# A change to a kernel

A Trainium2 kernel in raw Bass. Each change is traced through the code before it is run; then its result is given, and at the end why.

## The inputs

From the reference program:

~~~python
D_MODEL = 1024
BATCH = 1
SEQ = 512
DEPTH = 1
CHUNK = 64
EPS = 1e-6
FFN_DIM = 2816
GLA_HEADS = 4
GLA_DK = D_MODEL // 2
GLA_DV = D_MODEL
GLA_HK = GLA_DK // GLA_HEADS
GLA_HV = GLA_DV // GLA_HEADS
GLA_GK_RANK = 16
GLA_GATE_NORM = 16.0
SSM_D_INNER = 2 * D_MODEL
SSM_HEADDIM = 64
SSM_HEADS = SSM_D_INNER // SSM_HEADDIM
SSM_GROUPS = 8
SSM_HPG = SSM_HEADS // SSM_GROUPS
SSM_DSTATE = 128
SSM_CONV = 4
SSM_CONV_DIM = SSM_D_INNER + 2 * SSM_GROUPS * SSM_DSTATE
ATT_HEADS = 16
ATT_HD = D_MODEL // ATT_HEADS
ATT_W = ATT_HEADS * ATT_HD
ATT_LEFT_CHUNKS = 8
ATT_MAX_REL = 256
N_BRANCH = 3
IN_SIZES = (GLA_DK, GLA_DK, GLA_DV, GLA_DV, GLA_GK_RANK, SSM_D_INNER, SSM_CONV_DIM, SSM_HEADS, ATT_W, ATT_W, ATT_W, N_BRANCH * D_MODEL)
N_IN = sum(IN_SIZES)
kernel_name = 'hybrid_gla_ssd_chunkattn_macaron'
F32 = jnp.float32
~~~

The reference program's inputs, by name, type and shape:

~~~text
x: float32 [1, 512, 1024]
ffn1_norm: float32 [1, 1024]
ffn1_w_gate: float32 [1, 1024, 2816]
ffn1_w_up: float32 [1, 1024, 2816]
ffn1_w_down: float32 [1, 2816, 1024]
mix_norm: float32 [1, 1024]
w_in: float32 [1, 1024, 15408]
gla_w_gk: float32 [1, 16, 512]
gla_b_gk: float32 [1, 512]
gla_norm: float32 [1, 256]
ssm_conv_w: float32 [1, 4, 4096]
ssm_conv_b: float32 [1, 4096]
ssm_dt_bias: float32 [1, 32]
ssm_A_log: float32 [1, 32]
ssm_D: float32 [1, 32]
ssm_norm: float32 [1, 2048]
attn_rel_bias: float32 [1, 513, 16]
gate_bias: float32 [1, 3072]
w_branch_gla: float32 [1, 1024, 1024]
w_branch_ssm: float32 [1, 2048, 1024]
w_branch_attn: float32 [1, 1024, 1024]
w_out: float32 [1, 1024, 1024]
ffn2_norm: float32 [1, 1024]
ffn2_w_gate: float32 [1, 1024, 2816]
ffn2_w_up: float32 [1, 1024, 2816]
ffn2_w_down: float32 [1, 2816, 1024]
final_norm: float32 [1024]
~~~

## The kernel

This version passes the check below. Parts that the changes do not touch are left out, as marked.

~~~python
from contextlib import ExitStack
import numpy as np
import concourse.bass as bass
from concourse import mybir
F32 = mybir.dt.float32
F32R = mybir.dt.float32r
ALU = mybir.AluOpType
ACT = mybir.ActivationFunctionType
P = 128
T = 512
D = 1024
KT = D // P
FFN = 2816
FT = FFN // P
TT = T // P
# ... lines 16 to 18 left out
NG = 8
HPG = 4
HS = NG * HPG
# ... lines 22 to 35 left out
N_MERGE1 = N_SSM + 6 * NG
# ... lines 37 to 45 left out
W_MERGE1 = W_SSM + 6 * NG
# ... lines 47 to 52 left out
C_ALOG = C_GRP + 6 * NG
# ... lines 54 to 75 left out
ROUND = {
    "scalar": {
        "conv_begun": 4, "conv_tanh": 4, "x_copied": 1, "b_copied": 1, "decay_exp": 1, "z_tanh": 2,
        "ssm_squares": 4, "ssm_scaled_act": 2, "ssm_hi": 2,
        "gla_exp": 1, "gla_kt_copied": 1, "gla_r_tanh": 2, "gla_squares": 4, "gla_hi": 2,
        "att_qk_hi": 4, "att_p": 4, "att_pt_a": 4, "att_hi": 2,
# ... lines 82 to 93 stand in the diff
        "gla_a_done": 1, "gla_kt_turned": 1, "gla_u_done": 2, "gla_o_done": 1, "gla_turned": 1,
        "att_s": 2, "att_s_mid": 2, "att_turned": 4, "att_pv": 2,
    },
}
PER = {name: k for sems in ROUND.values() for name, k in sems.items()}
def after(name, r, j=0):
    return PER[name] * (r + 1) + j + 1
def last(name, r):
    return PER[name] * (r + 1) + PER[name] if not isinstance(r, int) or r >= 0 else PER[name]
def build(nc, a, out):
    ctx = ExitStack()
    with ctx:
        def sb(name, shape, dt=F32, stack=None):
            return (stack or ctx).enter_context(nc.sbuf_tensor(name, shape, dt))
        h = sb("h", [P, KT, T])
        r = ExitStack()
        UH = sb("UH", [P, KT, T], F32R, r)
        UL = sb("UL", [P, KT, T], F32R, r)
        r.close()
        r = ExitStack()
        GH = sb("GH", [P, KT, T], F32R, r)
# ... lines 115 to 122 stand in the diff
        WH01 = sb("WH01", [P, 2 * SLAB + TM_LATER], F32R)
        causal = sb("causal", [P, CH])
        half_gate_bias = sb("half_gate_bias", [P, 3 * KT])
        sb("gap0", [P, 112 - CH - 3 * KT])
# ... lines 127 to 132 left out
        ggrp = sb("ggrp", [P, 8])
# ... lines 134 to 143 left out
        late = ExitStack()
# ... lines 145 to 149 left out
        late.close()
# ... lines 151 to 153 left out
        early = ExitStack()
# ... lines 155 to 159 left out
        early.close()
        early = ExitStack()
        sb("first_gate", [P, T], F32, early)
        cum_rows = sb("cum_rows", [P, 2 * T], F32, early)
        early.close()
# ... lines 165 to 167 left out
        r = ExitStack()
        acc = sb("acc", [P, T], F32, r)
        sq = sb("sq", [P, 4, T], F32, r)
        HH = sb("HH", [P, FT, T], F32R, r)
        HL = sb("HL", [P, FT, T], F32R, r)
        hid = sb("hid", [P, RING, T], F32, r)
        r.close()
# ... lines 175 to 183 stand in the diff
        BT = sb("BT", [P, T], F32, w)
        CT = sb("CT", [P, T], F32, w)
        CV = sb("CV", [P, 2, T], F32, w)
        TH = sb("TH", [P, 2, T], F32, w)
        ZS = sb("ZS", [P, TT, 256], F32, w)
        prep = ExitStack()
        dtv = sb("dtv", [P, T], F32, prep)
        dtw = sb("dtw", [P, 6, P], F32, prep)
        prep.close()
        XDT = sb("XDT", [P, TT, 256], F32, w)
        XTE = sb("XTE", [P, TT, 256], F32, w)
        prep = ExitStack()
        un = sb("un", [P, KT, T], F32, prep)
        prep.close()
        XD = sb("XD", [P, TT, 256], F32, w)
        BK = sb("BK", [P, TT, P], F32, w)
        prep = ExitStack()
        cum_turned = sb("cum_turned", [P, P], F32, prep)
        prep.close()
# ... lines 203 to 206 left out
        Y = sb("Y", [P, TT, 256], F32, w)
# ... lines 208 to 211 left out
        w.close()
        r.close()
        r = ExitStack()
        w = ExitStack()
# ... lines 216 to 225 left out
        w.close()
# ... lines 227 to 229 left out
        w = ExitStack()
# ... lines 231 to 239 left out
        w.close()
        w = ExitStack()
# ... lines 242 to 248 left out
        w.close()
        w = ExitStack()
        MH = sb("MH", [P, KT, T], F32R, w)
        ML = sb("ML", [P, KT, T], F32R, w)
        w.close()
        r.close()
# ... lines 255 to 257 left out
        I34 = ctx.enter_context(nc.psum_tensor("I34", [P, 2 * T], F32))
        kept_rows = nc.dram_tensor("kept_rows", (2, TT * HS, CH), F32, kind="Internal").ap()
        sems = {}
        def sem(name):
            sems[name] = ctx.enter_context(nc.semaphore(name))
            return sems[name]
        slab_landed = [sem(f"slab_landed{s}") for s in range(RING)]
        split_hi, split_lo, slab_done = sem("split_hi"), sem("split_lo"), sem("slab_done")
        g_free = [sem(f"g_free{s}") for s in range(3)]
        gate_scaled, gate_ready, gate_rms, hid_ready, hh_ready, hl_ready = (
            sem("gate_scaled"), sem("gate_ready"), sem("gate_rms"), sem("hid_ready"), sem("hh_ready"), sem("hl_ready"))
        h_updated, squared, acc_updated = sem("h_updated"), sem("squared"), sem("acc_updated")
        acc_clear = sem("acc_clear")
        norm_sums, norm_var, norm_rstd, norm_bc = (
            sem("norm_sums"), sem("norm_var"), sem("norm_rstd"), sem("norm_bc"))
        ut_ready, uh_ready, ul_ready = sem("ut_ready"), sem("uh_ready"), sem("ul_ready")
        rms_ready, raw_taps, z_scaled, z_gated = (
            sem("rms_ready"), sem("raw_taps"), sem("z_scaled"), sem("z_gated"))
        x_landed = [sem(f"x_landed{m}") for m in range(KT)]
        first_landed, first_hi, first_lo, second_hi = (
# ... lines 278 to 284 stand in the diff
        dt_act, dt_dve, dt_pe = sem("dt_act"), sem("dt_dve"), sem("dt_pe")
        rows_turned, rows_copied, rows_kept, rows_landed, decay_bounded = (
            sem("rows_turned"), sem("rows_copied"), sem("rows_kept"), sem("rows_landed"), sem("decay_bounded"))
        gk_act, gk_dve, gk_pe, gk_pool = sem("gk_act"), sem("gk_dve"), sem("gk_pe"), sem("gk_pool")
        bias_landed = [sem(f"bias_landed{s}") for s in range(2)]
        bias_masked = sem("bias_masked")
        taps = sem("taps")
        for group in ROUND.values():
            for name in group:
                sem(name)
        def inc(ins, name):
            return ins.then_inc(sems[name], 1)
        HID0, GATE0, RES0 = 2, 1, 2
        def token_major(n):
            for base, rounds, places in ((N_SSM, NG, (4, 5)), (N_GLA, HG, (1, 2, 4, 5)), (N_ATT, NQ, (4, 5))):
# ... lines 300 to 305 left out
        def update(c):
            bank, k = c % 2, c // 2 % 2
            return (I01, I34)[c // 4][:, bank * T + k * 256:bank * T + (k + 1) * 256]
# ... lines 309 to 315 left out
        def head_psum(e, col, width):
            if col < 2 * T:
                return (I01, I34)[e][:, col:col + width]
# ... lines 319 to 321 left out
        def _(sp):
            slabs = a["slabs"]
            def load(n):
                sp.dma_start(RAW[:, n.slot:n.slot + 1, :],
                             slabs[bass.ds(n.value, 1)].rearrange("s p c -> p s c")
                             ).then_inc(slab_landed[n.slot], 16)
            sp.dma_start(cst[:, 0:C_CONV], a["cst"][:, 0:C_CONV]).then_inc(cst_landed, 16)
            cut = FIRST_PIECE * P
            sp.dma_start(RAW[:, 0, 0:cut], slabs[0, :, 0:cut]).then_inc(first_landed, 16)
            sp.dma_start(RAW[:, 0, cut:SLAB], slabs[0, :, cut:SLAB]).then_inc(slab_landed[0], 16)
            for m in range(X_BY_ACT, KT):
                sp.dma_start(h[:, m, :], a["x"][:, m, :]).then_inc(x_landed[m], 16)
            load(At(1))
            sp.wait_ge(x_landed[KT - 1], 16)
            load(At(2))
            sp.dma_start(cst[:, C_CONV:], a["cst"][:, C_CONV:]).then_inc(cst_rest, 16)
            sp.wait_ge(consts, N_CONSTS)
            for k in range(3):
                sp.dma_start(wgk_raw[32 * k:32 * k + 16, :], a["wgk"]).then_inc(wgk_landed, 16)
            def next_load(n):
                sp.wait_ge(split_lo, n.value - (RING - 1))
                load(n)
            def loads(begin, end):
# ... lines 345 to 347 left out
                with sp.Fori(whole, end // RING) as i:
                    for j in range(RING):
                        next_load(At(j, i, RING))
                for n in range(end // RING * RING, end):
# ... lines 352 to 361 stand in the diff
            next_load(At(ahead))
            move_y(0, (2, 3))
            with sp.Fori(0, NG - 2) as i:
# ... lines 365 to 369 left out
            loads(ahead + 6 * (NG - 2) + 1, N_SLABS)
            for m in range(0, KT, 2):
                sp.wait_ge(out_ready, m + 2)
                sp.dma_start(out[:, m:m + 2, HALVES[0]], h[:, m:m + 2, HALVES[0]]).then_inc(stored, 16)
            for m in range(1, KT, 2):
                sp.wait_ge(out_ready, KT + m + 1)
                sp.dma_start(out[:, m, HALVES[1]], h[:, m, HALVES[1]]).then_inc(stored, 16)
        @block.gpsimd
        def _(pool):
# ... lines 379 to 403 left out
                pool.wait_ge(norm_var, 4 + half_no)
                cols = slice(2 * half_no, 2 * half_no + 2)
                nc.gpsimd.tensor_tensor(rstd4[:, cols], var4[:, cols], minus_half[:, cols], ALU.pow).then_inc(norm_rstd, 1)
# ... lines 407 to 412 stand in the diff
                pool.wait_ge(sems["ssm_scaled_act"], last("ssm_scaled_act", g - 1))
                inc(nc.gpsimd.tensor_tensor(var4[:, 0:TT], ss4[:], four_eps[:], ALU.add), "ssm_var")
                pool.wait_ge(sems["ssm_var"], after("ssm_var", g))
                inc(nc.gpsimd.tensor_tensor(rstd4[:, 0:TT], var4[:, 0:TT], minus_half[:, 0:TT], ALU.pow), "ssm_rstd")
            def gla(hd):
                pool.wait_ge(sems["gla_var"], after("gla_var", hd))
                inc(nc.gpsimd.tensor_tensor(rstd4[:, 0:TT], var4[:, 0:TT], minus_half[:, 0:TT], ALU.pow), "gla_rstd")
            def ffn(f):
# ... lines 421 to 424 left out
                with pool.Fori(0, FT // 3) as i:
# ... lines 426 to 430 left out
            pool.wait_ge(wgk_split, 1)
            nc.gpsimd.tensor_tensor(WGK[32:64, :], wgk_raw[32:64, :], WGK[32:64, :].bitcast(F32),
                                    ALU.subtract).then_inc(wgk_split, 1)
# ... lines 434 to 443 stand in the diff
            for hd in range(HG - 1):
                gla(hd)
            k_last = At(W_GLA + 6 * (HG - 1) + 3)
# ... lines 447 to 455 left out
        def _(pe):
# ... lines 457 to 659 left out
            def ssm_turn(g):
                pe.wait_ge(sems["conv_done"], last("conv_done", g))
                pe.wait_ge(sems["ssm_y"], last("ssm_y", g - 1))
# ... lines 663 to 670 left out
            def ssm_cb_u(g):
# ... lines 672 to 683 left out
                pe.wait_ge(sems["ssm_y"], after("ssm_y", g - 1, 0))
# ... lines 685 to 695 left out
            def ssm_inter(g):
                pe.wait_ge(sems["ssm_chain"], last("ssm_chain", g))
                for c in range(NCH):
                    if c == NCH - 2:
                        pe.wait_ge(sems["m_ready"], after("m_ready", g))
# ... lines 701 to 730 left out
            def output_half(n, wn, half_no, thirds=range(3)):
# ... lines 732 to 735 left out
                ins = blocks(G[:, wn.slot, :], n, half_no * KT, half_no * KT + KT, SH, SL, half_no == 0,
# ... lines 737 to 769 left out
            def ssm_turn_back(g):
                turn_back(Y, I34, ("ssm_scaled", "ssm_scaled_act"), g, "ssm_turned")
# ... lines 772 to 774 left out
            with pe.Fori(1, NG - 1) as i:
# ... lines 776 to 778 left out
            g = NG - 1
# ... lines 780 to 782 left out
            pe.wait_ge(sems["ssm_lo"], last("ssm_lo", 3))
# ... lines 784 to 790 left out
            need_slab(n + 4)
            pe.wait_ge(sems["ssm_lo"], last("ssm_lo", NG - 2))
            output_part(n + 4, wn + 1, KT, 2 * KT - 2, SH, SL, False, False)
# ... lines 794 to 800 stand in the diff
                dst = (I01[:, 0:T], I01[:, T:], I34[:, 0:T], I34[:, T:])[hd]
                ins = mm(dst, WGK[:, hd * P:(hd + 1) * P], LR[:], start=True, stop=True)
            ins.then_inc(gk_pe, 1)
            output_part(n + 4, wn + 1, 2 * KT - 2, 2 * KT, SH, SL, False, True, KT - 2)
            output_part(n + 5, wn + 3, 2 * KT - 2, 2 * KT, SH, SL, False, True, KT - 2)
            with pe.Fori(0, 2) as i:
# ... lines 807 to 811 left out
            def gla_a(hd):
# ... lines 813 to 819 left out
                for j in range(TT):
                    ins = nc.tensor.transpose(I34[:, j * P:(j + 1) * P], KT_[:, j * P:(j + 1) * P], ident[:])
# ... lines 822 to 851 left out
            for hd in range(HG - 1):
                project(At(N_GLA + 6 * (hd + 1)), At(W_GLA + 6 * (hd + 1)), GLA_KINDS, {
                    0: lambda: gla_a(hd), 1: lambda: gla_u(hd), 4: lambda: gla_o(hd),
                    8: lambda: turn_back(GO, I34, ("gla_o_ready",), hd, "gla_turned")})
# ... lines 856 to 960 left out
        def _(act):
# ... lines 962 to 968 left out
            A = nc.scalar.activation
# ... lines 970 to 976 left out
            def raw_hi(m, stage):
# ... lines 978 to 982 left out
                A(UH[:, bass.ds(m, 1), :].rearrange("p a t -> p (a t)"), h[:, bass.ds(m, 1), :].rearrange("p a t -> p (a t)"),
                  ACT.Copy, scale=cst[:, bass.ds((C_N1, C_NM, C_N2)[k] + m, 1)]).then_inc(uh_ready, 1)
            def square(m, k, slot, wait=True):
# ... lines 986 to 990 left out
                A(sq[:, slot, :], h[:, bass.ds(m, 1), :].rearrange("p a t -> p (a t)"), ACT.Square).then_inc(squared, 1)
# ... lines 992 to 996 left out
            def ffn(f):
# ... lines 998 to 1000 left out
                def tile(ft, n, t, weights=True):
# ... lines 1002 to 1004 left out
                    A(hid[:, t, :], hid[:, t, :], ACT.Silu).then_inc(gate_ready, 1)
# ... lines 1006 to 1021 left out
                def down(m, n, t):
# ... lines 1023 to 1032 left out
                    if f and isinstance(m, int) and m == KT - 1:
                        act.wait_ge(acc_updated, 8 * 3 + m + 1)
                        for half_no in range(2):
                            act.wait_ge(h_updated, RES0 + 16 + KT + half_no)
                            cols = HALVES[half_no]
                            A(sq[:, t, cols], h[:, m, cols], ACT.Square).then_inc(squared, 1)
# ... lines 1039 to 1045 left out
            def dt_exp():
                act.wait_ge(cst_rest, 16)
                act.wait_ge(dt_dve, DT_ABS)
                A(dtw[:, 2, :], dtw[:, 1, :], ACT.Exp, scale=-1.0).then_inc(dt_act, 1)
                A(minus_a[:], cst[:, C_ALOG:C_ALOG + HS], ACT.Exp).then_inc(dt_act, 1)
# ... lines 1051 to 1062 left out
            def decays_bound(g):
                act.wait_ge(sems["seg_ready"], after("seg_ready", g))
                A(M[:], M[:], ACT.Relu, scale=-1.0).then_inc(decay_bounded, 1)
# ... lines 1066 to 1068 left out
            def decay_exps():
                act.wait_ge(dt_pe, 2)
                flat = SC[:].rearrange("p r h -> p (r h)")
                nc.scalar.copy(flat[:, 24 * HS:28 * HS], I34[:, 0:128]).then_inc(dt_act, 1)
                A(flat[:, 12 * HS:16 * HS], I34[:, 0:128], ACT.Exp).then_inc(dt_act, 1)
                A(flat[:, 8 * HS:12 * HS], I34[:, 128:256], ACT.Exp).then_inc(dt_act, 1)
                for odd, src in enumerate((I34[:, 256:384], I34[:, T:T + 128])):
                    A(SC[:, 16 + odd:24:2, :], src.rearrange("p (c h) -> p c h", h=HS), ACT.Exp).then_inc(dt_act, 1)
            def conv_begin(p, t, n, wn, weights=True):
# ... lines 1078 to 1083 left out
                act.wait_ge(sems["conv_done"], after("conv_done", p, t - 2))
# ... lines 1085 to 1104 left out
            def z_tanh(p, n, wn):
                act.wait_ge(slab_done, n.value + 2)
                act.wait_ge(sems["conv_done"], last("conv_done", p))
# ... lines 1108 to 1110 left out
            def ssm_copy_exp(g, n=None):
                act.wait_ge(sems["xb_turned"], after("xb_turned", g))
                act.wait_ge(sems["ssm_y"], last("ssm_y", g - 1))
                act.wait_ge(sems["group_norm"], after("group_norm", g))
                for rr in range(HPG):
                    ins = A(XD[:, :, rr * CH:(rr + 1) * CH],
                            I01[:].rearrange("p (j c) -> p j c", j=TT)[:, :, rr * CH:(rr + 1) * CH], ACT.Copy,
                            scale=ggrp[:, 2 + rr:3 + rr])
# ... lines 1119 to 1123 left out
            def squares(src, dump, dst, name, g, scale=1.0):
                for j in range(TT):
                    act.wait_ge(sems[name], after(name, g, j - 1))
                    inc(A(dump[:], src(j), ACT.Square, scale=scale, accum_out=dst[:, j:j + 1]), name)
            def ssm_squares(g):
                act.wait_ge(sems["ssm_y"], last("ssm_y", g))
                act.wait_ge(sems["ssm_chain"], last("ssm_chain", g))
                squares(lambda j: Y[:, j, :], ssm_dump, ss4, "ssm_squares", g, 1.0 / 16)
            def ssm_scale(g):
                act.wait_ge(sems["ssm_rstd"], last("ssm_rstd", g))
                for j in range(TT // 2):
                    inc(A(Y[:, j, :], Y[:, j, :], ACT.Copy, scale=rstd4[:, j:j + 1]), "ssm_scaled_act")
            def evict_hi(src, dstH, k0, scale, turned, g, name):
                act.wait_ge(sems[turned], last(turned, g))
                for f in range(2):
                    inc(A(dstH[:, bass.ds(k0 + f, 1), :].rearrange("p a t -> p (a t)"), src[:, f * T:(f + 1) * T],
                          ACT.Copy, scale=scale[f]), name)
            ssm_norm_cols = [ggrp[:, f:f + 1] for f in range(2)]
            gla_norm_cols = [cst[:, C_GN + f:C_GN + f + 1] for f in range(2)]
            def gate_tanh(wn, slot, n, col):
                act.wait_ge(slab_done, n.value + 1)
                A(gate_th[:, slot, :], G[:, wn.slot, :], ACT.Tanh, bias=half_gate_bias[:, bass.ds(col, 1)],
                  scale=0.5).then_inc(g_free[wn.slot], 1)
# ... lines 1147 to 1176 left out
            def ssm_first():
# ... lines 1178 to 1193 left out
                rows_load(0)
                raw_z(n + 4, wn + 4)
                conv_begin(1, 0, n + 6, wn + 6, False)
                ssm_copy_exp(0, n + 8)
                for s in range(2):
                    act.wait_ge(z_scaled, 2 * s + 2)
                    inc(A(Y[:, 2 * s:2 * s + 2, :], ZS[:, 2 * s:2 * s + 2, :], ACT.Tanh, scale=0.5), "z_tanh")
            def ssm_hi(g):
# ... lines 1202 to 1209 stand in the diff
                act.wait_ge(sems["ssm_turned"], last("ssm_turned", 0))
                for f in range(2):
                    inc(A(SH[:, 2 * NG - 2 + f, :], I34[:, f * T:(f + 1) * T], ACT.Copy, scale=ssm_norm_cols[f]), "ssm_hi")
            def ssm_round(p, n, wn, inner, not_last=True):
                first = isinstance(p, int) and p == 1
                for t in range(4):
                    if first and t == 0:
# ... lines 1217 to 1219 left out
                    if t == 0 and not first:
                        ssm_copy_exp(inner, n + 3)
                    if first and t == 1:
# ... lines 1223 to 1231 stand in the diff
                decays_bound(p)
                if not_last:
                    rows_load(p + 1)
# ... lines 1235 to 1239 left out
            with act.Fori(0, NG - 3) as i:
                ssm_round(i + 2, At(N_SSM + 12, i, 6), At(W_SSM + 12, i, 6), i + 1)
            ssm_round(NG - 1, At(N_SSM + 6 * (NG - 1)), At(W_SSM + 6 * (NG - 1)), NG - 2, False)
            g = NG - 1
            n, wn = At(N_MERGE1), At(W_MERGE1)
            gate_tanh(wn, 0, n, KT)
            hi(n + 3)
# ... lines 1247 to 1254 stand in the diff
            for s in (6, 7, 8):
                hi(n + s)
            act.preload_act_table_set("natural_log_exp_and_others")
            for hd in range(HG):
                act.wait_ge(gk_dve, 2 * (hd + 1))
                A(EX[:, hd, :], EX[:, hd, :], ACT.Exp, scale=-1.0).then_inc(gk_act, 1)
                act.wait_ge(gk_act, 2 * hd + 1)
                A(EX[:, hd, :], EX[:, hd, :], ACT.Ln, bias=1.0).then_inc(gk_act, 1)
# ... lines 1263 to 1271 left out
            def gla_exps(p):
                act.wait_ge(sems["gla_t"], last("gla_t", p))
                A(EX[:, 0, :], TB[:, 0, :], ACT.Exp, scale=1 / GATE_NORM)
                A(EX[:, 1, :], TB[:, 0, :], ACT.Exp, scale=-1 / GATE_NORM)
                A(EX[:, 2, :], BB[:, p, :], ACT.Exp, scale=1 / GATE_NORM)
                A(EX[:, 3, :], TB[:, 1, :], ACT.Exp, scale=1 / GATE_NORM)
                act.wait_ge(sems["gla_chain"], last("gla_chain", p - 1))
                b_last = BB[:, p, :].rearrange("p (c t) -> p c t", t=CH)[:, :, CH - 1]
                inc(A(EL[:], b_last, ACT.Exp, scale=1 / GATE_NORM), "gla_exp")
            def gla_proj(p, n, wn, inner):
# ... lines 1282 to 1285 left out
                if inner is not None:
                    act.wait_ge(sems["gla_kt_turned"], after("gla_kt_turned", inner))
                    inc(nc.scalar.copy(KK[:].rearrange("p j c -> p (j c)"), I34[:, 0:T]), "gla_kt_copied")
# ... lines 1289 to 1296 left out
                if inner is not None:
                    gla_squares(inner)
# ... lines 1299 to 1301 left out
                for s in range(2):
                    inc(A(GTH[:, s, :], G[:, (wn + 4 + s).slot, :], ACT.Tanh, scale=0.5), "gla_r_tanh")
                hi(n + 7)
                hi(n + 8)
                if inner is not None:
                    evict_hi(I34, GH, 2 * inner, gla_norm_cols, "gla_turned", inner, "gla_hi")
# ... lines 1308 to 1320 left out
            def att_out(q, t, n, wn):
# ... lines 1322 to 1324 left out
                inc(A((AQH, AKH)[kind][:, f, :], G[:, (wn + t).slot, :], ACT.Copy, scale=(ATT_SCALE, 1.0)[kind]),
# ... lines 1326 to 1365 left out
            def merge2_part(nt, kind, n, wn, ahead=True):
# ... lines 1367 to 1370 left out
                if kind == 3:
                    act.wait_ge(m_final, nt + 1)
                    A(MH[:, bass.ds(nt, 1), :].rearrange("p a t -> p (a t)"),
                      merged[:, bass.ds(nt, 1), :].rearrange("p a t -> p (a t)"), ACT.Copy,
                      scale=0.5).then_inc(mh_ready, 1)
# ... lines 1376 to 1418 left out
        def _(dve):
# ... lines 1420 to 1426 left out
            def tile_of(ap, k):
                return ap[:, bass.ds(k, 1), :].rearrange("p a t -> p (a t)")
            def lo(n):
# ... lines 1430 to 1432 left out
                V.tensor_tensor(slab(WL, n), RAW[:, n.slot, :], slab(WH, n).bitcast(F32),
                                ALU.subtract).then_inc(split_lo, 1)
# ... lines 1435 to 1441 left out
            def raw_lo(m, stage):
                dve.wait_ge(uh_ready, 8 * stage + m + 1)
                col = (C_N1, C_NM, None, C_N2)[stage]
                V.scalar_tensor_tensor(tile_of(UL, m), tile_of(h, m), cst[:, bass.ds(col + m, 1)],
                                       tile_of(UH, m).bitcast(F32), ALU.mult, ALU.subtract).then_inc(ul_ready, 1)
# ... lines 1447 to 1449 left out
            def take_rms(k):
                dve.wait_ge(norm_bc, k + 1)
                V.tensor_copy(rms[:], I34[:, 0:T]).then_inc(rms_ready, 1)
# ... lines 1453 to 1476 left out
            def ffn(f):
                n0, nd = (N_FFN1, N_DOWN1) if f == 0 else (N_FFN2, N_DOWN2)
                def tile(ft, n, t):
                    first = isinstance(ft, int) and ft == 0
# ... lines 1481 to 1499 left out
                    V.tensor_tensor(tile_of(HL, ft), hid[:, t, :], tile_of(HH, ft).bitcast(F32),
                                    ALU.subtract).then_inc(hl_ready, 1)
# ... lines 1502 to 1579 left out
            def norm_mixer():
# ... lines 1581 to 1583 left out
                def scaled_lo(m):
                    dve.wait_ge(uh_ready, 16 + m + 1)
                    V.tensor_tensor(NL[:, m, :], un[:, m, :], NH[:, m, :].bitcast(F32),
                                    ALU.subtract).then_inc(ul_ready, 1)
# ... lines 1588 to 1617 left out
                V.tensor_tensor(LR[64:LR_ROWS, :], dtv[64:LR_ROWS, :], LR[64:LR_ROWS, :].bitcast(F32),
                                ALU.subtract).then_inc(lr_ready, 1)
                for m in range(4, KT):
                    scaled_lo(m)
            def conv_consts(p):
                dve.wait_ge(sems["conv_begun"], last("conv_begun", p - 1))
                inc(V.tensor_scalar(gconv[:, 0:20], cst[:, bass.ds(C_CONV + 20 * p, 20)], 0.5, None, ALU.mult), "conv_const")
                dve.wait_ge(sems["conv_const"], after("conv_const", p))
            def group_scalars(g):
                inc(V.tensor_copy(gsc[:], SC[:, 0:24, bass.ds(HPG * g, HPG)]), "group_const")
                dve.wait_ge(sems["group_const"], after("group_const", g))
            def decay_logs(g):
                dve.wait_ge(rows_landed, 32 * (g + 1))
                dve.wait_ge(sems["intra_done"], last("intra_done", g - 1))
                inc(V.tensor_tensor(M[:], cum_rows[:].rearrange("p (j r t) -> p j r t", j=TT, t=CH),
                                    bc(SC[:, 24:28, bass.ds(HPG * g, HPG)], CH), ALU.subtract), "seg_ready")
            def group_norm(g):
                dve.wait_ge(sems["x_copied"], last("x_copied", g - 1))
                inc(V.tensor_copy(ggrp[:, 2:6], cst[:, bass.ds(C_GRP + 6 * g + 2, 4)]), "group_norm")
            def group_gain(g):
# ... lines 1638 to 1660 stand in the diff
            def conv_taps(p, t, n, wn, taps_back=(1, 2, 3)):
                raw = isinstance(p, int) and p == 0
                cv, src = CV[:, t % 2, :], raw_x(t) if raw else G[:, wn.slot, :]
                dve.wait_ge(sems["conv_begun"], after("conv_begun", p, t))
# ... lines 1665 to 1674 left out
            def conv_silu(p, t):
# ... lines 1676 to 1682 left out
                inc(V.scalar_tensor_tensor(dst, TH[:, t % 2, :], 1.0, CV[:, t % 2, :], ALU.add, ALU.mult), "conv_done")
# ... lines 1684 to 1704 left out
            def ssm_m(g):
                dve.wait_ge(sems["cb_masked"], after("cb_masked", g))
                dve.wait_ge(sems["decay_exp"], after("decay_exp", g))
                inc(V.tensor_tensor(M[:], M[:], CBM[:].unsqueeze(2).to_broadcast([P, TT, HPG, CH]), ALU.mult),
                    "m_ready")
            def ssm_chain(g):
# ... lines 1711 to 1713 left out
                for c in range(7):
                    u = update(c)
                    dve.wait_ge(sems["u_done"], after("u_done", g, 0 if c < 4 else 1))
                    if c == 0:
                        inc(V.tensor_copy(SS[:, 1, :], u), "ssm_chain")
                        k += 1
                    else:
                        dve.wait_ge(sems["ssm_chain"], after("ssm_chain", g, k - 1))
                        inc(V.tensor_tensor(heads(ST[:]), heads(SS[:, c, :]), bc(gsc[:, 16 + c, :], CH), ALU.mult),
                            "ssm_chain")
                        k += 1
                        dve.wait_ge(sems["ssm_chain"], after("ssm_chain", g, k - 1))
                        inc(V.tensor_tensor(SS[:, c + 1, :], ST[:], u, ALU.add), "ssm_chain")
                        k += 1
                assert k == PER["ssm_chain"]
            def ssm_y(g):
                dve.wait_ge(sems["inter_done"], after("inter_done", g))
                if not isinstance(g, int) or g > 0:
                    dve.wait_ge(y_blocks, g)
                yf = Y[:].rearrange("p j c -> p (j c)")
                inc(V.tensor_tensor(heads(yf), heads(I34[:]), rows(3), ALU.mult), "ssm_y")
                dve.wait_ge(sems["ssm_y"], after("ssm_y", g, 0))
                dve.wait_ge(sems["intra_done"], after("intra_done", g))
                inc(V.tensor_tensor(yf, yf, I01[:], ALU.add), "ssm_y")
                dve.wait_ge(sems["ssm_y"], after("ssm_y", g, 1))
                dve.wait_ge(sems["x_copied"], after("x_copied", g))
                inc(V.tensor_tensor(yf, yf, XD[:].rearrange("p j c -> p (j c)"), ALU.add), "ssm_y")
                dve.wait_ge(sems["ssm_y"], after("ssm_y", g, 2))
                inc(V.tensor_tensor(yf, yf, ZS[:].rearrange("p j c -> p (j c)"), ALU.mult), "ssm_y")
            def ssm_scale(g):
                dve.wait_ge(sems["ssm_rstd"], last("ssm_rstd", g))
                for j in range(TT // 2, TT):
                    inc(V.tensor_scalar(Y[:, j, :], Y[:, j, :], rstd4[:, j:j + 1], None, ALU.mult), "ssm_scaled")
            def evict_lo(src, dH, dL, k0, scale, hi_name, g, name):
                for f in range(2):
                    dve.wait_ge(sems[hi_name], after(hi_name, g, f))
                    inc(V.scalar_tensor_tensor(tile_of(dL, k0 + f), src[:, f * T:(f + 1) * T], scale[f],
                                               tile_of(dH, k0 + f).bitcast(F32), ALU.mult, ALU.subtract), name)
# ... lines 1752 to 1757 left out
            def merge2_part(nt, kind, n, wn, gate_wn):
# ... lines 1759 to 1765 left out
                if kind == 3:
                    dve.wait_ge(mh_ready, nt + 1)
                    V.scalar_tensor_tensor(tile_of(ML, nt), tile_of(merged, nt), 0.5, tile_of(MH, nt).bitcast(F32),
                                           ALU.mult, ALU.subtract).then_inc(ml_ready, 1)
# ... lines 1770 to 1780 left out
            V.tensor_tensor(slab(WL, At(0))[:, 0:cut], RAW[:, 0, 0:cut], slab(WH, At(0))[:, 0:cut].bitcast(F32),
                            ALU.subtract).then_inc(first_lo, 1)
            raw_lo(1, 0)
            dve.wait_ge(split_hi, 1)
            V.tensor_tensor(slab(WL, At(0))[:, cut:SLAB], RAW[:, 0, cut:SLAB], slab(WH, At(0))[:, cut:SLAB].bitcast(F32),
                            ALU.subtract).then_inc(split_lo, 1)
# ... lines 1787 to 1798 left out
            def ssm_first():
# ... lines 1800 to 1807 left out
                group_gain(0)
# ... lines 1809 to 1814 left out
            def first_z():
                for s in range(2):
                    z = ZS[:, 2 * s:2 * s + 2, :]
                    dve.wait_ge(sems["z_tanh"], after("z_tanh", 0, s))
                    V.scalar_tensor_tensor(z, Y[:, 2 * s:2 * s + 2, :], 1.0, z, ALU.add, ALU.mult).then_inc(z_gated, 1)
                dve.wait_ge(z_gated, 2)
            def ssm_round(p, n, wn, inner):
                first = isinstance(p, int)
                if not first:
                    conv_consts(p)
                    group_norm(inner)
                for t in range(4):
                    if t == 2 and first:
                        lo(n + 5)
                    if t == 1 and first:
                        ssm_cb(inner)
                        ssm_chain(inner)
                    if t or not first:
                        conv_taps(p, t, n + t, wn + t)
                    if t == 1 and first:
                        ssm_m(inner)
                    if t == 0 and not first:
                        ssm_x(inner)
                    if t != 2 or not first:
                        lo(n + t + 3)
                    if t == 1 and not first:
                        ssm_cb(inner)
                        ssm_chain(inner)
                        ssm_m(inner)
                    if t == 2 and first:
                        first_z()
                        ssm_y(inner)
                    conv_silu(p, t)
                    if t == 0 and first:
                        decay_logs(0)
                    if t == 2 and not first:
                        ssm_y(inner)
                if first:
                    ssm_scale(inner)
                decay_logs(p)
                if not first:
                    ssm_scale(inner)
                turn_y(inner)
                z_silu(p, wn + 4)
                lo(n + 7)
# ... lines 1860 to 1866 stand in the diff
            ssm_first()
            ssm_round(1, At(N_SSM + 6), At(W_SSM + 6), 0)
            with dve.Fori(0, NG - 2) as i:
# ... lines 1870 to 1872 left out
            g = NG - 1
# ... lines 1874 to 1877 left out
            ssm_cb(g)
            ssm_chain(g)
            ssm_m(g)
# ... lines 1881 to 1887 stand in the diff
            lo(n + 6)
            take_output(wn + 1, wn, n + 4, 0, 0)
            lo(n + 7)
# ... lines 1891 to 1893 left out
            for hd in range(HG):
                src = (I01[:, 0:T], I01[:, T:], I34[:, 0:T], I34[:, T:])[hd]
# ... lines 1896 to 1909 left out
            for hd in range(HG):
                dve.wait_ge(gk_act, 2 * hd + 2)
                V.scalar_tensor_tensor(TB[:, hd % 2, :], BB[:, hd, :], 0.0, EX[:, hd, :], ALU.min,
                                       ALU.subtract).then_inc(gk_dve, 1)
# ... lines 1914 to 1921 left out
            def gla_proj(p, n, wn, inner):
                dve.wait_ge(sems["gla_exp"], last("gla_exp", p - 1))
                b3 = chunks(BB[:, p, :])
                inc(V.tensor_tensor(chunks(TB[:, 0, :]), b3, bc(b3[:, :, CH // 2], CH), ALU.subtract), "gla_t")
                inc(V.tensor_tensor(chunks(TB[:, 1, :]), bc(b3[:, :, CH - 1], CH), b3, ALU.subtract), "gla_t")
                lo(n + 3)
                if inner is not None:
                    gla_a_chain(inner)
# ... lines 1930 to 1937 left out
                if inner is not None:
                    gla_out(inner)
# ... lines 1940 to 1952 left out
                if inner is not None:
                    evict_lo(I34, GH, GL, 2 * inner, gla_norm_cols, "gla_hi", inner, "gla_lo")
# ... lines 1955 to 1965 left out
            def gla_out(hd):
                dve.wait_ge(sems["gla_squares"], last("gla_squares", hd))
                inc(V.tensor_scalar(var4[:, 0:TT], gss4[:], 4.0 / 256, 4 * EPS, ALU.mult, ALU.add), "gla_var")
                dve.wait_ge(sems["gla_rstd"], last("gla_rstd", hd))
# ... lines 1970 to 1975 left out
            def att_score(q, f, e):
# ... lines 1977 to 1981 left out
                for i in (3, 2, 0, 1):
                    o, wd = P_OFF[i], (i + 1) * P
                    inc(V.tensor_tensor_reduce(out=PR[:, e, o:o + wd], in0=head_psum(e, o, wd), in1=bias[:, e, T - wd:T],
                                               scale=1.0, scalar=-3.0e38, op0=ALU.add, op1=ALU.max,
# ... lines 1986 to 2007 left out
            def att_qk_lo(q, t):
# ... lines 2009 to 2012 left out
                V.scalar_tensor_tensor((AQL, AKL)[kind][:, f, :], G[:, wn.slot, :], (ATT_SCALE, 1.0)[kind],
                                       (AQH, AKH)[kind][:, f, :].bitcast(F32), ALU.mult,
                                       ALU.subtract).then_inc(g_free[wn.slot], 1)
# ... lines 2016 to 2074 left out
def score_order():
    starts = []
    for e, tiles in enumerate(((3, 2, 1, 0), (1, 3, 2, 0))):
        at = 0
# ... lines 2079 to 2082 left out
    return tuple((e, i, which) for at, e, i, which in sorted(starts, key=lambda s: s[:2]))
# ... lines 2084 to 2099 left out
    return np.concatenate(parts, axis=1).reshape(-1, P, SLAB)
# ... lines 2101 to 2106 left out
    for at in (0, 32, 64):
# ... lines 2108 to 2171 left out
~~~

## The check

Each version is built for the chip and then run in the instruction-level simulator with its race detector on. The run must end, and the outputs must be finite and agree with the reference within bounds. A version can fail by a data race, a semaphore race, a deadlock, NaN or inf, wrong values, a read of memory that it has not written, or a refusal by the build. The simulator fills memory that was never written with NaN and refuses most reads of bytes that still belong to an earlier tile.

## Change 1, to the kernel above

~~~diff
--- before.py
+++ after.py
@@ -82,12 +82,12 @@
     },
     "vector": {
         "conv_const": 1, "group_const": 1, "group_norm": 1, "group_gain": 1, "seg_ready": 1, "xdt_ready": 1, "xte_ready": 1, "cb_masked": 1,
-        "m_ready": 1, "conv_done": 4, "ssm_chain": 13, "ssm_y": 4, "ssm_scaled": 2, "ssm_lo": 2,
+        "m_ready": 1, "conv_done": 4, "ssm_chain": 13, "ssm_y": 4, "ssm_scaled": 2,
         "gla_t": 2, "gla_qh": 1, "gla_qt": 1, "gla_kh": 1, "gla_a_masked": 1, "gla_chain": 7, "gla_var": 1,
         "gla_o_ready": 4, "gla_lo": 2,
         "att_scored": 16, "att_neg": 4, "att_recip": 4, "att_scaled": 16, "att_pt_b": 6, "att_lo": 2,
     },
-    "gpsimd": {"ssm_var": 1, "ssm_rstd": 1, "gla_rstd": 1},
+    "gpsimd": {"ssm_lo": 2, "ssm_var": 1, "ssm_rstd": 1, "gla_rstd": 1},
     "tensor": {
         "xb_turned": 1, "cb_done": 1, "u_done": 2, "intra_done": 1, "inter_done": 1,
         "ssm_turned": 1,
@@ -115,8 +115,8 @@
         GL = sb("GL", [P, KT, T], F32R, r)
         r.close()
         r = ExitStack()
-        sb("y_turned_at", [P, 2 * NG - 4, T], F32, r)
-        y_turned = sb("y_turned", [P, 2 * TT, P], F32, r)
+        y_turned = sb("y_turned", [P, 4, 2 * TT, 32], F32, r)
+        y_rows = sb("y_rows", [P, 4, 2 * TT, 32], F32, r)
         r.close()
         SH = sb("SH", [P, 2 * NG, T], F32R)
         RAW = sb("RAW", [P, RING, SLAB])
@@ -175,9 +175,6 @@
         NH = sb("NH", [P, KT, T], F32R)
         NL = sb("NL", [P, KT, T], F32R)
         r = ExitStack()
-        w = ExitStack()
-        SU = sb("SU", [P, 2 * NG, T], F32, w)
-        w.close()
         SL = sb("SL", [P, 2 * NG, T], F32R, r)
         w = ExitStack()
         XT = sb("XT", [P, 2, T], F32, w)
@@ -278,7 +275,7 @@
             sem("first_landed"), sem("first_hi"), sem("first_lo"), sem("second_hi"))
         cst_landed, cst_rest, wgk_landed, wgk_split, lr_split = (
             sem("cst_landed"), sem("cst_rest"), sem("wgk_landed"), sem("wgk_split"), sem("lr_split"))
-        y_blocks, y_moved = sem("y_blocks"), sem("y_moved")
+        y_blocks, y_moved, ssm_lo_end = sem("y_blocks"), sem("y_moved"), sem("ssm_lo_end")
         consts, half_bias, lr_ready = sem("consts"), sem("half_bias"), sem("lr_ready")
         m_sum, m_final, mh_ready, ml_ready = sem("m_sum"), sem("m_final"), sem("mh_ready"), sem("ml_ready")
         out_ready, stored, last_done = sem("out_ready"), sem("stored"), sem("last_done")
@@ -352,10 +349,11 @@
                     next_load(At(n))
             def move_y(g, parts):
                 sp.wait_ge(y_blocks, g + 1)
+                if parts[0] == 0 and (not isinstance(g, int) or g > 0):
+                    sp.wait_ge(sems["ssm_lo"], last("ssm_lo", g - 1))
                 for b in parts:
                     for q in range(4):
-                        sp.dma_start(SU[32 * q:32 * q + 32, bass.ds(2 * g, 2), :].rearrange("p f (j c) -> p (f j) c", c=P)[:, :, 32 * b:32 * b + 32],
-                                     y_turned[32 * b:32 * b + 32, :, 32 * q:32 * q + 32]).then_inc(y_moved, 16)
+                        sp.dma_start(y_rows[32 * q:32 * q + 32, b], y_turned[32 * b:32 * b + 32, q]).then_inc(y_moved, 16)
             ahead = N_SSM + 16
             loads(RING, ahead)
             move_y(0, (0, 1))
@@ -407,6 +405,16 @@
             def norm(k):
                 pool.wait_ge(norm_var, k + 1)
                 nc.gpsimd.tensor_tensor(rstd4[:, 0:TT], var4[:, 0:TT], minus_half[:, 0:TT], ALU.pow).then_inc(norm_rstd, 1)
+            def ssm_lo(g):
+                for f in range(2):
+                    pool.wait_ge(sems["ssm_hi"], after("ssm_hi", g, f))
+                    for j in range(TT):
+                        ins = nc.gpsimd.scalar_tensor_tensor(
+                            SL[:, bass.ds(2 * g + f, 1), j * P:(j + 1) * P].rearrange("p a (b c) -> p (a b) c", c=32),
+                            y_rows[:, :, TT * f + j, :], ggrp[:, f:f + 1],
+                            SH[:, bass.ds(2 * g + f, 1), j * P:(j + 1) * P].rearrange("p a (b c) -> p (a b) c", c=32).bitcast(F32),
+                            ALU.mult, ALU.subtract)
+                    inc(ins, "ssm_lo")
             def ssm(g):
                 pool.wait_ge(sems["ssm_squares"], last("ssm_squares", g))
                 pool.wait_ge(sems["ssm_scaled"], last("ssm_scaled", g - 1))
@@ -434,10 +442,11 @@
             pool.wait_ge(wgk_split, 2)
             ffn(0)
             norm(1)
-            with pool.Fori(0, NG - 1) as i:
+            ssm(0)
+            with pool.Fori(1, NG) as i:
+                ssm_lo(i - 1)
                 ssm(i)
-            ssm(NG - 1)
-            pool.wait_ge(sems["ssm_lo"], last("ssm_lo", NG - 1))
+            pool.wait_ge(ssm_lo_end, 2)
             nc.gpsimd.memset(RM[:], 1.0).then_inc(gk_pool, 1)
             pool.wait_ge(gk_pool, 1)
             nc.gpsimd.memset(RM[:].rearrange("p (c t) -> p c t", t=CH)[:, :, 0:1], 0.0).then_inc(gk_pool, 1)
@@ -794,7 +803,7 @@
             ssm_turn_back(g)
             need_slab(n + 5)
             output_part(n + 5, wn + 3, KT, 2 * KT - 2, SH, SL, False, False)
-            pe.wait_ge(sems["ssm_lo"], last("ssm_lo", NG - 1))
+            pe.wait_ge(ssm_lo_end, 2)
             pe.wait_ge(lr_ready, 1)
             pe.wait_ge(wgk_split, 2)
             for hd in range(HG):
@@ -1202,8 +1211,8 @@
                 act.wait_ge(sems["group_gain"], after("group_gain", g))
                 act.wait_ge(y_moved, 256 * (g + 1))
                 for f in range(2):
-                    inc(A(SH[:, bass.ds(2 * g + f, 1), :].rearrange("p a t -> p (a t)"),
-                          SU[:, bass.ds(2 * g + f, 1), :].rearrange("p a t -> p (a t)"),
+                    inc(A(SH[:, bass.ds(2 * g + f, 1), :].rearrange("p a (j b c) -> p (a j) b c", b=4, c=32),
+                          y_rows[:, :, TT * f:TT * f + TT, :].rearrange("p b j c -> p j b c"),
                           ACT.Copy, scale=ssm_norm_cols[f]), "ssm_hi")
             def ssm_hi_last():
                 act.wait_ge(sems["group_gain"], after("group_gain", NG - 1))
@@ -1223,9 +1232,9 @@
                         decays_bound(0)
                         rows_load(1)
                         decays(0)
+                    if t == 2 and not first:
+                        ssm_hi(inner - 1)
                     if t == 3:
-                        if not first:
-                            ssm_hi(inner - 1)
                         ssm_squares(inner)
                     conv_tanh(p, t, wn + t)
                 ssm_scale(inner)
@@ -1247,8 +1256,8 @@
             ssm_copy_exp(g)
             hi(n + 4)
             gate_tanh(wn + 2, 1, n + 2, KT + 1)
+            ssm_hi(g - 1)
             hi(n + 5)
-            ssm_hi(g - 1)
             ssm_squares(g)
             ssm_scale(g)
             ssm_hi_last()
@@ -1638,23 +1647,21 @@
                 dve.wait_ge(sems["ssm_hi"], last("ssm_hi", g - 1))
                 dve.wait_ge(sems["ssm_lo"], last("ssm_lo", g - 1))
                 inc(V.tensor_copy(ggrp[:, 0:2], cst[:, bass.ds(C_GRP + 6 * g, 2)]), "group_gain")
-            def ssm_lo(g):
-                dve.wait_ge(sems["group_gain"], after("group_gain", g))
-                dve.wait_ge(y_moved, 256 * (g + 1))
-                for f in range(2):
-                    dve.wait_ge(sems["ssm_hi"], after("ssm_hi", g, f))
-                    inc(V.scalar_tensor_tensor(tile_of(SL, 2 * g + f), tile_of(SU, 2 * g + f), ssm_norm_cols[f],
-                                               tile_of(SH, 2 * g + f).bitcast(F32), ALU.mult, ALU.subtract), "ssm_lo")
             def ssm_lo_last():
                 dve.wait_ge(sems["group_gain"], after("group_gain", NG - 1))
-                evict_lo(I34, SH, SL, 2 * NG - 2, ssm_norm_cols, "ssm_hi", NG - 1, "ssm_lo")
+                for f in range(2):
+                    dve.wait_ge(sems["ssm_hi"], after("ssm_hi", NG - 1, f))
+                    V.scalar_tensor_tensor(SL[:, 2 * NG - 2 + f, :], I34[:, f * T:(f + 1) * T], ssm_norm_cols[f],
+                                           SH[:, 2 * NG - 2 + f, :].bitcast(F32), ALU.mult,
+                                           ALU.subtract).then_inc(ssm_lo_end, 1)
             def turn_y(g):
                 dve.wait_ge(sems["ssm_scaled"], last("ssm_scaled", g))
                 dve.wait_ge(sems["ssm_scaled_act"], last("ssm_scaled_act", g))
                 if not isinstance(g, int) or g > 0:
                     dve.wait_ge(y_moved, 256 * g)
                 for f in range(2):
-                    ins = V.transpose(y_turned[:, TT * f:TT * f + TT, :], Y[:, :, f * P:(f + 1) * P])
+                    ins = V.transpose(y_turned[:, :, TT * f:TT * f + TT, :].rearrange("p q j c -> p j q c"),
+                                      Y[:, :, f * P:(f + 1) * P].rearrange("p j (q c) -> p j q c", c=32))
                 ins.then_inc(y_blocks, 1)
             taps_n = [0]
             taps_base = [0]
@@ -1860,7 +1867,6 @@
                 group_scalars(p)
                 lo(n + 8)
                 if not first:
-                    ssm_lo(inner - 1)
                     group_gain(inner)
             ssm_norm_cols = [ggrp[:, f:f + 1] for f in range(2)]
             gla_norm_cols = [cst[:, C_GN + f:C_GN + f + 1] for f in range(2)]
@@ -1881,7 +1887,6 @@
             lo(n + 4)
             ssm_y(g)
             lo(n + 5)
-            ssm_lo(g - 1)
             group_gain(g)
             ssm_scale(g)
             ssm_lo_last()
~~~

### Trace

1. Hunks in order, no judgement yet.
 - `ROUND`: `ssm_lo` (2 a round) moves from "vector" to "gpsimd".
 - Allocation: the spacer `y_turned_at` `[P, 2 * NG - 4, T]` goes. `y_turned` becomes `[P, 4, 2*TT, 32]`, and a new `y_rows` has the same shape; each is 4096 bytes a partition. Both stand on `r`, closed just before `SH`.
 - `SU` is removed, and the semaphore `ssm_lo_end` is added.
 - `move_y` writes `y_rows` and gains a wait on `ssm_lo`.
 - gpsimd gains `ssm_lo(g)`, called with `i - 1` before `ssm(i)`. Its wait before `RM` becomes `ssm_lo_end` at 2, and so does PE's.
 - Scalar: `ssm_hi` reads `y_rows` and moves to t == 2, and before `hi(n + 5)` in the tail.
 - Vector: `ssm_lo` goes, `ssm_lo_last` increments `ssm_lo_end`, and `turn_y` writes the new layout.

2. Counts of `ssm_lo`. `after` and `last` carry a base of PER, so round g ends at 2g + 4. The pool loop runs i = 1..7, thus `ssm_lo(0)` to `ssm_lo(6)`, reaching 16 = `last("ssm_lo", 6)`. Round 7 belongs to `ssm_lo_end`: two increments, waited at 2 by PE and pool. Who raises the base of PER is in left-out lines; the entry moved with the engine that now increments. The counts agree.

3. Index map of the move. Before, SU[32q+r, f, 128j+32b+c] came from old y_turned[32b+r, 4f+j, 32q+c]. Now y_rows[32q+r, b, 4f+j, c] comes from y_turned[32b+r, q, 4f+j, c], and `turn_y` writes block (j, q) to [q, 4f+j]. `ssm_hi` reads `p b j c -> p j b c` against an output split `(j b c)`, both [128, 4, 4, 32]. The pool form per j is [128, 4, 32] on all three tensors. The map is right. `y_moved` still rises by 4·4·16 = 256 a round.

4. Operands of the pool instruction. SL, y_rows, SH and `ggrp` are SBUF, so the Trainium skill's rule that GpSimd cannot touch PSUM is not offended. The last round, whose source is `I34` in PSUM, stays on the vector engine.

5. Does the pool see landed data and a current gain? `ssm_lo(g)` waits only on `ssm_hi`. Scalar's `ssm_hi(g)` waited on `group_gain` after g and on `y_moved` at 256(g+1) before it incremented, so both orders carry over.

6. Is there a cycle? `move_y(g, (0,1))` waits on `ssm_lo(g-1)`, which needs `ssm_hi(g-1)`, which needs `move_y(g-1)` and `group_gain(g-1)`; all lie one round back. `ssm_hi(g-1)` sits at t == 2 of the round with inner = g, ahead of `ssm_squares(g)`, matching the pool order `ssm_lo(i - 1)` then `ssm(i)`. No cycle shows.

7. Where do the new tiles lie? `h` comes first. UH and UL fill 32 KiB and close; GH and GL take the same start and close; then `y_turned` and `y_rows` stand on `r`, which closes. Then `SH = sb("SH", [P, 2 * NG, T], F32R)` takes that same start, with 16 tiles of 2048 bytes. The nested stacks reuse freed space, as the old SU over SL also did. So the spacer had a task: 12 tiles of 2 KiB put the old `y_turned` at 24..28 KiB, on SH[12] and SH[13], which only `ssm_hi(6)` writes, after the last move was waited for.

8. New placement: `y_turned` is bytes 0..4095, which is SH[0] and SH[1]. `y_rows` is bytes 4096..8191, which is SH[2] and SH[3]. In `y_rows` one b takes 8·32·4 = 1024 bytes, so SH[2] covers b = 0, 1 and SH[3] covers b = 2, 3. What do the rounds do to these bytes?

9. Round g = 0: `ssm_hi(0)` writes SH[0] and SH[1] over `y_turned`, whose moves have landed (`y_moved` 256). It reads `y_rows`, which it does not touch. Then `turn_y(1)` writes `y_turned`, therefore SH[0] and SH[1], before the tail's `output_half` uses them. SH for group 0 is lost.

10. Round g = 1 (scalar round p = 3, inner = 2). After `y_moved` reaches 512:
 - f = 0 writes SH[2], which is y_rows b = 0, 1, while the same instruction reads `y_rows` for all four b.
 - f = 1 reads `y_rows[:, :, 4:8, :]`, including b = 0, 1 just overwritten, with no wait on the f = 0 `ssm_hi` increment between. It writes SH[3], which is b = 2, 3.
 - Pool `ssm_lo(1)`, f = 0, waits `after("ssm_hi", 1, 0)` = 2·2 + 1 = 5, the first increment of the round only. It then reads `y_rows[:, :, j, :]` for all four b.

11. Is the pool's read ordered with scalar's f = 1 write of SH[3]? Pool needs 5; the f = 1 activation brings 6. Scalar waits for nothing of the pool between f = 0 and f = 1. So a pool read of b = 2, 3 and a scalar write of the same bytes run with nothing between them. The Trainium skill (architecture overview) says engines run in parallel and synchronize only through semaphores, and calls unsynced concurrent access to the same memory a real hazard. This is a data race, present whatever the timing.

12. Later places. Rounds 2 to 6 write SH[4] to SH[13], clear of the tiles, but every later `turn_y` and `move_y` rewrites SH[0..3]. GH and GL over the region come after PE's wait on `ssm_lo` for NG - 2. UH readers finish before `turn_y(0)`, through PE's `inter_done(0)`.

13. Weighing. The counts, the index map and the waits are sound. The dropped spacer puts `y_turned` and `y_rows` under SH[0..3]. The first fault the detector should meet is at group 1: scalar's SH[2] and SH[3] writes against unordered `y_rows` reads on the pool and on scalar itself. If the race went unreported, a refusal for bytes written under another name would be likely, ahead of wrong values. The forecast is a data race.

Verdict before the run: it fails with a data race (chance of passing: 4 in 100).

### Result

The version was refused by the build.

~~~text
ValueError: I-359: Engine Pool is invalid for TensorScalarPtr instruction. Must be DVE. A scalar_tensor_tensor runs only on the Vector engine (DVE), and the compiler refuses the program. Use nc.vector.scalar_tensor_tensor
  line 2173, in kernel: build(nc, aps, out)
  line 375, in build: @block.gpsimd
  line 447, in _: ssm_lo(i - 1)
  line 412, in ssm_lo: ins = nc.gpsimd.scalar_tensor_tensor(
~~~

## Trying a fix

I-359 names engine Pool and `TensorScalarPtr`. Line 447, `ssm_lo(i - 1)`, calls the new pool `ssm_lo`, whose line 412 issues `nc.gpsimd.scalar_tensor_tensor`; that runs only on the Vector engine. Step 4 checked memory spaces, not this. The remaining printed uses are on `V`. A repair can compute gain times row minus SH on the pool with instructions it has: `tensor_tensor` mult in place in `y_rows`, a semaphore wait, then `tensor_tensor` subtract. Moving it back to Vector would undo the change. The build stopped before the fault of steps 7 to 9 could show: without its spacer, `y_turned` lies on SH[0..1] and `turn_y(1)` overwrites `ssm_hi(0)`. The 24 KiB spacer returns, so the two 4 KiB tiles end exactly at SH's 32 KiB.

~~~diff
--- before.py
+++ after.py
@@ -116,4 +116,5 @@
         r.close()
         r = ExitStack()
+        sb("y_turned_at", [P, 2 * NG - 4, T], F32, r)
         y_turned = sb("y_turned", [P, 4, 2 * TT, 32], F32, r)
         y_rows = sb("y_rows", [P, 4, 2 * TT, 32], F32, r)
@@ -277,4 +278,5 @@
             sem("cst_landed"), sem("cst_rest"), sem("wgk_landed"), sem("wgk_split"), sem("lr_split"))
         y_blocks, y_moved, ssm_lo_end = sem("y_blocks"), sem("y_moved"), sem("ssm_lo_end")
+        y_gained = sem("y_gained")
         consts, half_bias, lr_ready = sem("consts"), sem("half_bias"), sem("lr_ready")
         m_sum, m_final, mh_ready, ml_ready = sem("m_sum"), sem("m_final"), sem("mh_ready"), sem("ml_ready")
@@ -407,12 +409,16 @@
                 nc.gpsimd.tensor_tensor(rstd4[:, 0:TT], var4[:, 0:TT], minus_half[:, 0:TT], ALU.pow).then_inc(norm_rstd, 1)
             def ssm_lo(g):
+                pool.wait_ge(sems["ssm_hi"], last("ssm_hi", g))
                 for f in range(2):
-                    pool.wait_ge(sems["ssm_hi"], after("ssm_hi", g, f))
+                    rows_f = y_rows[:, :, TT * f:TT * f + TT, :].rearrange("p b j c -> p b (j c)")
+                    nc.gpsimd.tensor_tensor(rows_f, rows_f, ggrp[:, f:f + 1].unsqueeze(2).to_broadcast([P, 4, P]),
+                                            ALU.mult).then_inc(y_gained, 1)
+                    pool.wait_ge(y_gained, 2 * g + f + 1)
                     for j in range(TT):
-                        ins = nc.gpsimd.scalar_tensor_tensor(
+                        ins = nc.gpsimd.tensor_tensor(
                             SL[:, bass.ds(2 * g + f, 1), j * P:(j + 1) * P].rearrange("p a (b c) -> p (a b) c", c=32),
-                            y_rows[:, :, TT * f + j, :], ggrp[:, f:f + 1],
+                            y_rows[:, :, TT * f + j, :],
                             SH[:, bass.ds(2 * g + f, 1), j * P:(j + 1) * P].rearrange("p a (b c) -> p (a b) c", c=32).bitcast(F32),
-                            ALU.mult, ALU.subtract)
+                            ALU.subtract)
                     inc(ins, "ssm_lo")
             def ssm(g):
~~~

The pool already runs `tensor_tensor` with a float32 bitcast input and an F32R output, so the refusal should go. The product overwrites `y_rows` only after both `ssm_hi` increments, and `move_y` refills it after `ssm_lo`. `ssm_hi_last` writes SH[14..15] over `y_rows` only after `group_gain` for NG - 1 has waited on `ssm_lo` for NG - 2. Remaining risks are the stride-0 gain, the four-dimensional transpose and left-out lines that the build has not reached. Passing is more likely than not. Chance of passing: 72 in 100.

The patched version passed the check.

The run confirms that the pool accepts the split into two `tensor_tensor` operations and that the rest of the change, with the spacer back and the longer wait on `ssm_hi`, passes in the simulator; the patched version was not run on a chip. The patch cures the fault. It gives up the dropped spacer, and the pool now waits for both `ssm_hi` increments, so its f = 0 work no longer overlaps the scalar engine's f = 1. The spacer was not tested alone.

## Why change 1 failed

The rule comes from the message: gpsimd does not take a `scalar_tensor_tensor`, whatever memory its operands lie in. Before the change the same arithmetic stood on the vector engine, which takes it; the last round's, in `ssm_lo_last`, still stands there. The refusal arises while the pool block is being built, so nothing was simulated and no semaphore value or address played a part.

On a chip. The build refuses this version, so no program exists and nothing reaches a chip.

The trace in hindsight. Step 4 went wrong. It headed itself "Operands of the pool instruction", checked only that the tensors lie in SBUF, and never asked whether gpsimd takes `scalar_tensor_tensor` at all. The printed code gave a warning, not a proof: every other printed `scalar_tensor_tensor` is issued through `V`, while the printed gpsimd arithmetic is `tensor_tensor`, even for `ALU.pow` and for adding `four_eps`.

The failing version never ran steps 8 to 11. By the printed allocations their layout holds: `y_turned` on SH[0] and SH[1], `y_rows` on SH[2] and SH[3]. The patched version restored the spacer together with the new instructions, so its pass agrees with that reading but does not show which fault would have come first. Step 13 ranked a simulator fault first without having cleared the build. Step 2's count of 16 holds.

To carry over. When a change moves an instruction to another engine, check first that the engine accepts that instruction, not only that it can reach the memories; a `scalar_tensor_tensor` runs only on the Vector engine, and on gpsimd the build stops before any race can show.
